# A change to a kernel

A Trainium2 kernel in raw Bass. Each change is traced through the code before it is run; then its result is given, and at the end why.

## The inputs

From the reference program:

~~~python
D_MODEL = 1024
BATCH = 1
SEQ = 512
DEPTH = 2
DEC_BATCH = 8
DEC_SEQ = 8
PAST_LEN = 1024
PAGE_SIZE = 128
N_A_LAYERS = DEPTH // 2
N_B_LAYERS = DEPTH - N_A_LAYERS
D_RNN = D_MODEL
N_LRU_BLOCKS = 8
LRU_BLOCK = D_RNN // N_LRU_BLOCKS
CONV_WIDTH = 4
LRU_C = 8.0
N_HEADS = 8
HEAD_DIM = D_MODEL // (2 * N_HEADS)
V_DIM = 2 * HEAD_DIM
D_FF = 2816
ROPE_THETA = 10000.0
Q_BLOCK = 128
NORM_EPS = 1e-6
N_ADA = 9
kernel_name = "yoco_hawk_diff_attn_macaron_adaln"
~~~

The reference program's inputs, by name, type and shape:

~~~text
x_prompt: float32 [1, 512, 1024]
x_sample: float32 [8, 8, 1024]
c_prompt: float32 [1, 1024]
c_sample: float32 [8, 1024]
state_conv: float32 [1, 8, 3, 1024]
state_h: float32 [1, 8, 1024]
cache_k: float32 [80, 128, 8, 2, 64]
cache_v: float32 [80, 128, 8, 128]
page_table: int32 [8, 8]
ada_w: float32 [2, 1024, 9216]
ada_b: float32 [2, 9216]
norm_g: float32 [2, 3, 1024]
ffn_w_gu: float32 [2, 2, 1024, 5632]
ffn_w_d: float32 [2, 2, 2816, 1024]
a_w_in: float32 [1, 1024, 2048]
a_conv_w: float32 [1, 4, 1024]
a_conv_b: float32 [1, 1024]
a_w_rg: float32 [1, 8, 128, 128]
a_b_rg: float32 [1, 1024]
a_w_ig: float32 [1, 8, 128, 128]
a_b_ig: float32 [1, 1024]
a_lambda: float32 [1, 1024]
a_w_out: float32 [1, 1024, 1024]
kv_ada_w: float32 [1024, 2048]
kv_ada_b: float32 [2048]
kv_norm_g: float32 [1024]
w_kv: float32 [1024, 2048]
b_w_q: float32 [1, 1024, 1024]
b_lambda: float32 [1, 4, 64]
b_subln_g: float32 [1, 128]
b_w_o: float32 [1, 1024, 1024]
final_g: float32 [1024]
~~~

## The kernel

This version passes the check below. Parts that the changes do not touch are left out, as marked.

~~~python
from contextlib import ExitStack
import math
import numpy as np
import concourse.bass as bass
from concourse import mybir
F32 = mybir.dt.float32
F32R = mybir.dt.float32r
I32 = mybir.dt.int32
ALU = mybir.AluOpType
ACT = mybir.ActivationFunctionType
AXX = mybir.AxisListType.X
P = 128
D_MODEL = 1024
SEQ = 512
DEC_BATCH = 8
DEC_SEQ = 8
PAST_LEN = 1024
PAGE = 128
# ... lines 19 to 27 left out
KT = D_MODEL // P
FT = D_FF // P
S_TOK = DEC_BATCH * DEC_SEQ
T = SEQ + S_TOK
TH = T // 2
PB = SEQ - TH
NC_ = 1 + DEC_BATCH
N_PAGES = PAST_LEN // PAGE
PADS = CONV_W - 1
SEG = PADS + DEC_SEQ
TPAD = PADS + SEQ + DEC_BATCH * SEG
TC = TPAD - PADS
TCH = TC // 2
S0 = SEQ + PADS
# ... lines 42 to 47 stand in the diff
N_MOD_TILES = 2 * ADA_TILES + 2 * KT
CONST = {}
_at = 0
for _name, _n in (("ident", P), ("ones", P), ("cond", KT * NC_), ("ada_b", N_MOD_TILES), ("norm_g", 6 * KT),
                  ("kv_g", KT), ("final_g", KT), ("conv_w", KT * CONV_W), ("conv_b", KT), ("b_rg", KT), ("b_ig", KT),
                  ("lru_lambda", KT), ("subln_g", 1), ("lam_p", 4 * HEAD_DIM), ("st_conv", KT * DEC_BATCH * PADS),
                  ("st_h", KT * DEC_BATCH), ("cos", T), ("sin", T), ("causal", P), ("smask", DEC_BATCH * S_TOK),
                  ("comb", S_TOK), ("map0", 1), ("map1", 1), ("fold", NC_)):
# ... lines 56 to 66 left out
CREDITS = {"k_out0": 16, "k_out1": 16, "v_out0": 16, "v_out1": 16, "w_done": 2, "w_lo": 2, "s0_free": 2,
           "s1_free": 2, "ada_done": 2, "ada_rows": 2, "ada_evac": 2,
           "norm_p": 2, "norm_s": 2, "norm_lo": 4, "res_tmp": 1, "h_lo": 2, "mod_ready": 1,
           "rg_conv": NCV, "rg_scan": 2 * NSC, "rg_gate": NGA, "gates_done": 2, "rope_done": 2, "v_turned": 1,
# ... lines 71 to 73 left out
def trunk(nc, consts, xT, page_table, ada_w, w_gu, w_d8, w_d6, w_in, w_gate, w_out, w_kv, w_q, w_o, k_cache, v_cache,
# ... lines 75 to 77 left out
    count = {"u": 0, "ada": ADA_FIRST, "norm": 0, "stat": 1, "h": 0, "res": 0, "rope": 0}
# ... lines 79 to 84 left out
    def down(**more):
        stage("down", 4, row=0, **more)
# ... lines 87 to 89 left out
    def ffn(layer, which):
# ... lines 91 to 95 left out
        for c, tiles in enumerate(CHUNKS):
            has_ada = not (layer == 1 and which == 1)
            stage("up", tiles, src=w_gu[2 * layer + which], row=first, has_ada=has_ada)
            count["h"] += tiles
            count["ada"] += tiles if has_ada else 0
# ... lines 101 to 107 left out
    stage("rglru", 8, src=w_in, row=0)
# ... lines 109 to 112 left out
    stage("kv", 8, src=w_kv, row=0)
    count["rope"] += 8
    ffn(1, 0)
    mixer_norm(L1_TILE0 + 24, CONST["norm_g"][0] + 8 * 4, True)
    stage("q", 4, src=w_q, row=0)
    count["rope"] += 8
# ... lines 119 to 123 left out
    assert count["ada"] * 2 == N_MOD_TILES
    with ExitStack() as ctx:
        def sb(name, shape, dt=F32, where=None):
            return (where or ctx).enter_context(nc.sbuf_tensor(name, shape, dt))
        cst = sb("cst", [P, N_CONST])
        x = sb("x", [P, KT, T])
        raw = [sb(f"raw{j}", [P, UNIT]) for j in range(2)]
# ... lines 131 to 138 stand in the diff
        hf = [sb(f"hf{j}", [P, T]) for j in range(2)]
        nt = [sb(f"nt{j}", [P, T]) for j in range(2)]
        mt = [*hf, *sg]
        rstd = sb("rstd", [P, T])
        small = sb("small", [P, 256])
        s_tmp = small[:, 0:S_TOK]
        r_tmp = small[:, S_TOK:2 * S_TOK]
# ... lines 146 to 169 left out
        pt_sb = sb("pt_sb", [1, DEC_BATCH * N_PAGES], I32)
        conv_sb = sb("conv_sb", [P, KT, NC_, PADS])
        h_sb = sb("h_sb", [P, KT, NC_])
        region = {}
        def laid(key, below, *tensors):
            with ExitStack() as part:
                if below:
                    sb("below_" + key, [P, below], F32, part)
                for name, shape, dt in tensors:
                    region[name] = sb(name, shape, dt, part)
# ... lines 180 to 189 stand in the diff
             ("gw0", [P, 256], F32), ("gw1", [P, 256], F32))
        laid("rope", 4 * hh + 2 * UNIT, ("swapped", [P, T], F32), ("rope_a", [P, T], F32),
             ("rope_b", [P, T], F32))
        laid("rope_out", 2 * hh, ("rk0", [P, T], F32), ("rk1", [P, T], F32), ("vraw", [P, T], F32),
             ("vt0", [P, SEQ], F32), ("vt1", [P, SEQ], F32), ("vts0", [S_TOK, P], F32), ("vts1", [S_TOK, P], F32))
        laid("attention", 0, ("kr0", [P, 4, N_HEADS, PAGE], F32), ("kr1", [P, 4, N_HEADS, PAGE], F32),
             *[(f"vr{i}", [P, N_HEADS * P], F32) for i in range(4)],
             ("qs", [P, N_HEADS, S_TOK], F32), ("ks", [P, N_HEADS, S_TOK], F32),
             ("vs", [S_TOK, N_HEADS, P], F32))
        att0 = 8192 + 4096 + 2 * N_HEADS * S_TOK + N_HEADS * P
        laid("att_prompt", att0, ("qh0", [P, SEQ], F32), ("qh1", [P, SEQ], F32), ("kh0", [P, SEQ], F32),
             ("kh1", [P, SEQ], F32), ("vh0", [P, 4, P], F32), ("vh1", [P, 4, P], F32), ("pp0", [P, 2, SEQ], F32),
             ("pp1", [P, 2, SEQ], F32), ("oT", [P, N_HEADS, T], F32), ("qbd", [P, N_HEADS * 144], F32),
             ("probs", [P, PAST_LEN + S_TOK], F32))
        laid("subln", 0, *[(f"sq{j}", [P, T], F32) for j in range(4)],
# ... lines 205 to 212 stand in the diff
        swapped, rope_a, rope_b = R["swapped"], R["rope_a"], R["rope_b"]
        rk, vraw, vt, vts = [R["rk0"], R["rk1"]], R["vraw"], [R["vt0"], R["vt1"]], [R["vts0"], R["vts1"]]
        kr, vr = [R["kr0"], R["kr1"]], [R[f"vr{i}"] for i in range(4)]
        oT, qs, ks, vs = R["oT"], R["qs"], R["ks"], R["vs"]
        qh, kh, vh = [R["qh0"], R["qh1"]], [R["kh0"], R["kh1"]], [R["vh0"], R["vh1"]]
        pp, att, attT = [R["pp0"], R["pp1"]], nt[0][:, 0:SEQ], nt[1][:, 0:SEQ]
        sq, rs = [R[f"sq{j}"] for j in range(4)], [R[f"rs{j}"] for j in range(N_HEADS)]
        qbd, probs, cmat, aT = R["qbd"], R["probs"], s_tmp, rstd
        new_sc, o_rows = hf[0][:, 0:S_TOK], [sg[0][0:S_TOK, 0:512], sg[1][0:S_TOK, 0:512]]
        ps = ctx.enter_context(nc.psum_tensor("ps", [P, 8, 512], F32))
# ... lines 223 to 227 left out
        def c(name, a=0, b=None):
            at, n = CONST[name]
            return cst[:, at + a:at + (n if b is None else b)]
        def by_seq(ap):
            return ap.rearrange("p (b s) -> p b s", b=DEC_BATCH)
        def seq_cols(tile, first, n, seg=SEG):
            base = tile[:, first:first + (DEC_BATCH - 1) * seg + n]
            return bass.AP(base.tensor, base.offset, [list(base.ap[0]), [seg, DEC_BATCH], [1, n]])
        ident, ones = c("ident"), c("ones")
        sems = {}
        def sem(name):
            if name not in sems:
# ... lines 240 to 248 stand in the diff
                     "coef_ready", "att_part", "s_small", "k_full0", "k_full1", *[f"v_full{i}" for i in range(4)],
                     "qbd_zero", "qbd_ready", "smasked", "smax", "snmx", "srs", "so_sq", "so_ln", "so_sum",
                     "so_rs", "so_n", "qs_in", "state_out",
                     "rg_pad", *CREDITS):
            sem(name)
        def count(name, n):
            return n + CREDITS.get(name, 0)
        def credit(eng, *names):
            for name in names:
                eng.sem_inc(sems[name], CREDITS[name])
        block = ctx.enter_context(nc.Block())
        @block.sync
# ... lines 261 to 286 stand in the diff
                    sp.wait_ge(sems["rg_scan"], NSC * KT + CREDITS["rg_scan"])
                if s["units"]:
                    for i in range(s.get("loaded", 0) // 2, s["units"] // 2):
# ... lines 290 to 296 stand in the diff
                if s["kind"] == "attention":
                    for j in range(2):
                        unit_load(w_o, j, u0 + j, j)
                    def head_load(h, j):
                        sp.wait_ge(sems["pv_done"], 4 * (h - 1) + CREDITS["pv_done"])
                        f = sems[f"ph_full{j}"]
                        sp.dma_start(qh[j][:, :], qT[h, :, 0:SEQ]).then_inc(f, 16)
                        sp.dma_start(kh[j][:, :], kT_out[h, :, 0:SEQ]).then_inc(f, 16)
                        sp.dma_start(vh[j][:, :, :], v_prompt[h]).then_inc(f, 16)
                    def page_of(b, p, cache):
                        return sp.value_load(pt_sb[0:1, bass.ds(b * N_PAGES + p, 1)], min_val=0,
                                             max_val=cache.shape[0] - 1)
                    def k_load(b, g):
                        pages = [page_of(b, 4 * g + p, k_cache) for p in range(4)]
                        sp.wait_ge(sems["kg_done"], 2 * (b - 1) + g + 1 + CREDITS["kg_done"])
                        for p in range(4):
                            sp.dma_start(kr[g][:, p, :, :], k_cache[bass.ds(pages[p], 1)].rearrange(
                                "o p (h n) -> p (o h) n", h=N_HEADS)).then_inc(sems[f"k_full{g}"], 16)
                    def v_load(b, g):
                        for p in range(4 * g, 4 * g + 4):
                            page = page_of(b, p, v_cache)
                            sp.wait_ge(sems["v_used"], N_PAGES * b + p - 3 + CREDITS["v_used"])
                            sp.dma_start(vr[p % 4][:, :], v_cache[bass.ds(page, 1)].rearrange(
# ... lines 320 to 326 left out
                    sp.wait_ge(sems["pt_in"], 16)
                    sp.wait_ge(sems["w_done"], u0 + CREDITS["w_done"])
                    k_load(0, 0)
                    for j in range(2):
                        sp.wait_ge(sems[f"k_out{j}"], 16 * 8 + CREDITS[f"k_out{j}"])
                        sp.wait_ge(sems[f"v_out{j}"], 16 * 8 + CREDITS[f"v_out{j}"])
                    sp.dma_start(qs[:, :, :], qT[:, :, SEQ:T].rearrange("h p s -> p h s")).then_inc(sems["qs_in"], 16)
                    sp.dma_start(ks[:, :, :], kT_out[:, :, SEQ:T].rearrange("h p s -> p h s"))\
                        .then_inc(sems["s_small"], 16)
                    sp.dma_start(vs[:, :, :], v_sample.rearrange("h s e -> s h e")).then_inc(sems["s_small"], 16)
# ... lines 337 to 348 left out
                if s["kind"] == "final":
                    n0 = 8 * s["norm"]
                    for i in range(0, 4):
                        for j in range(2):
                            sp.wait_ge(sems["norm_p"], n0 + 2 * i + j + 1 + CREDITS["norm_p"])
                            sp.dma_start(yT[2 * i + j], hf[j][:, :]).then_inc(sems[f"out_y{j}"], 16)
                    sp.wait_ge(sems["rg_conv"], NCV * KT + CREDITS["rg_conv"])
                    sp.wait_ge(sems["rg_scan"], NSC * KT + CREDITS["rg_scan"])
                    sp.dma_start(conv_out, conv_sb[:, :, :, :]).then_inc(sems["state_out"], 16)
                    sp.dma_start(h_out, h_sb[:, :, :]).then_inc(sems["state_out"], 16)
                    sp.wait_ge(sems["state_out"], 32)
                    for j in range(2):
                        sp.wait_ge(sems[f"out_y{j}"], 16 * 4 + CREDITS[f"out_y{j}"])
        @block.tensor
        def _(pe):
# ... lines 364 to 382 stand in the diff
                    if ready:
                        pe.wait_ge(sems[ready], first + k + 1 + CREDITS[ready])
                    whi = w_hi[j][:, k, P * half_tile:P * half_tile + P]
                    wlo = w_lo[j][:, k, P * half_tile:P * half_tile + P]
                    for n in range(2):
                        for r in (rhs_hi, rhs_lo):
                            pe.matmul(ps[:, 2 * s + n, 0:TH], whi, r[:, k, TH * n:TH * n + TH],
                                      start=(k == 0 and r is rhs_hi), stop=False)
                    for n in range(2):
                        mm = pe.matmul(ps[:, 2 * s + n, 0:TH], wlo, rhs_hi[:, k, TH * n:TH * n + TH],
                                       start=False, stop=(k == k_tiles - 1))
                mm.then_inc(sems[done], 1)
            def unit(u, j, rhs_hi, rhs_lo, k_tiles, ready, first, a=None, between=None):
                pe.wait_ge(sems["w_lo"], u + 1 + CREDITS["w_lo"])
                pe.wait_ge(sems["s0_free"], u + CREDITS["s0_free"])
                tile_products(j, 0, rhs_hi, rhs_lo, 0, k_tiles, ready if j == 0 else None, first, "out0_full")
# ... lines 399 to 403 left out
                tile_products(j, 1, rhs_hi, rhs_lo, 1, k_tiles, None, 0, "w_done")
                if a is not None:
                    ada_turn(a, j)
            def column_sums(st):
                pe.wait_ge(sems["sq_sum"], 9 * st + 9)
                for n in range(2):
# ... lines 410 to 416 stand in the diff
                    ada_turn(2 * i + j, j)
            for s in plan:
                u0, a0, n0 = s["u"], s["ada"], 8 * s["norm"]
                if s["kind"] == "norm" and s["norm"] == 0:
                    column_sums(0)
                if s["kind"] == "rglru":
                    def gates(n, j, i):
# ... lines 424 to 426 left out
                        for g in range(2):
                            for q in range(2):
                                mm = pe.matmul(ps[:, 4 + 2 * g + q, 0:TCH], gw[j][:, P * g:P * g + P],
                                               xc[j][:, TCH * q:TCH * q + TCH], start=True, stop=True)
                        mm.then_inc(sems["gates_done"], 1)
# ... lines 432 to 438 left out
                if s["kind"] in ("up", "kv", "q"):
                    for i in range(0, s["units"] // 2):
                        for j in range(2):
                            u = u0 + 2 * i + j
                            unit(u, j, hh_hi, hh_lo, KT, "norm_lo", n0 - 8,
                                 a0 + 2 * i + j if s["kind"] == "up" and s["has_ada"] else None)
# ... lines 445 to 459 left out
                if s["kind"] == "attention":
                    def scores(i, j, t):
                        n = P * (i + 1)
                        pe.wait_ge(sems["p_ready"], t + CREDITS["p_ready"])
                        for m in range(2):
                            rows = slice(64 * m, 64 * m + 64)
                            mm = pe.matmul(ps[:, 4 + m, 0:n], qh[j][rows, P * i:P * i + P], kh[j][rows, 0:n],
                                           start=True, stop=True)
                        mm.then_inc(sems["sc_full"], 1)
                    def turn(n, i, t, more):
# ... lines 470 to 473 left out
                        for b in range(i + 1):
                            mm = pe.transpose(ps[:, 6, P * b:P * b + P], att[:, P * b:P * b + P], ident)
                        mm.then_inc(sems["tp_done"], 1)
                    def weigh(h, i, j, t):
# ... lines 478 to 480 left out
                        for b in range(i + 1):
                            mm = pe.matmul(ps[:, 7, P * i:P * i + P], vh[j][:, b, :], attT[:, P * b:P * b + P],
                                           start=(b == 0), stop=(b == i))
                        mm.then_inc(sems["pv_done"], 1)
                    def page_scores(b, g):
# ... lines 486 to 488 left out
                        for h in range(N_HEADS):
                            mm = pe.matmul(ps[:, g, :].rearrange("p (n k) -> p n k", k=PAGE),
                                           qbd[:, P * h:P * h + P], kr[g][:, :, h, :],
                                           start=(h == 0), stop=(h == N_HEADS - 1))
                        mm.then_inc(sems["kg_done"], 1)
                    def new_scores(b, t):
                        pe.wait_ge(sems["attT_ready"], t + CREDITS["attT_ready"])
                        for h in range(N_HEADS):
                            mm = pe.matmul(ps[:, 6, 0:S_TOK], qbd[:, P * h:P * h + P], ks[:, h, :],
                                           start=(h == 0), stop=(h == N_HEADS - 1))
                        mm.then_inc(sems["ss_full"], 1)
# ... lines 500 to 507 left out
                    def page_outputs(b, g):
                        if g == 0:
                            pe.wait_ge(sems["at_ready"], b + 1 + CREDITS["at_ready"])
                        for p in range(4 * g, 4 * g + 4):
                            pe.wait_ge(sems[f"v_full{p % 4}"], 32 * b + 16 * g + 16)
                            for q in range(2):
                                mm = pe.matmul(ps[0:S_TOK, 2 + q, :], aT[:, S_TOK * p:S_TOK * p + S_TOK],
                                               vr[p % 4][:, 512 * q:512 * q + 512], start=(p == 0), stop=False)
                            mm.then_inc(sems["v_used"], 1)
                        if g == 1:
                            for q in range(2):
                                mm = pe.matmul(ps[0:S_TOK, 2 + q, :], aT[0:S_TOK, PAST_LEN // 2:PAST_LEN // 2 + S_TOK],
                                               vs[:, 4 * q:4 * q + 4, :].rearrange("s h e -> s (h e)"),
                                               start=False, stop=True)
                            mm.then_inc(sems["pvs_done"], 1)
                    def pick(b):
                        pe.wait_ge(sems["os_rows"], b + 1)
                        for h in range(N_HEADS):
                            mm = pe.matmul(ps[:, 3, 8 * h:8 * h + 8], o_rows[h // 4][:, P * (h % 4):P * (h % 4) + P],
                                           ident[0:S_TOK, 8 * h:8 * h + 8], start=True, stop=True)
                        mm.then_inc(sems["os_picked"], 1)
                    def round_(n, half, j, more):
                        pe.wait_ge(sems[f"ph_full{j}"], 48 * half + 48)
                        for i in range(4):
# ... lines 532 to 542 left out
                            turn(n, i, t, more)
# ... lines 544 to 555 left out
                    for h in range(N_HEADS):
# ... lines 557 to 559 left out
                        for n in range(2):
                            mm = pe.matmul(ps[:, 2 * (h % 4) + n, 0:TH], ones, sq[h % 4][:, TH * n:TH * n + TH],
                                           start=True, stop=True)
                        mm.then_inc(sems["so_sum"], 1)
        @block.scalar
        def _(act):
            credit(act, "ada_rows", "norm_p", "rg_gate", "p_ready", "attT_ready", "sp_ready", "at_ready")
            def split_unit(u, j):
                act.wait_ge(sems[f"raw_full{j}"], 16 * (u[0] + 1))
                act.wait_ge(sems["w_done"], u[1] - 1 + CREDITS["w_done"])
                act.activation(w_hi[j][:, :, :].rearrange("p k n -> p (k n)"), raw[j][:, :], ACT.Copy)\
                   .then_inc(sems["w_hi"], 1)
# ... lines 572 to 594 stand in the diff
                act.activation(sg[j][:, :], x[:, k, :], ACT.Square).then_inc(sems["sq_full"], 1)
            def statistics(st):
                act.wait_ge(sems["sums_full"], st + 1)
                act.activation(halves(rstd[:, :]), ps[:, 6:8, 0:TH], ACT.Ln, scale=1.0 / D_MODEL,
# ... lines 599 to 613 stand in the diff
                act.activation(sg[k][:, :], x[:, k, :], ACT.Square).then_inc(sems["sq_full"], 1)
            for i in range(1, KT // 2):
                for j in range(2):
                    square(0, 2 * i + j, j)
            split_unit((0, 0), 0)
            act.wait_ge(sems["setup_done"], 1)
            statistics(0)
            for s in plan:
                u0, h0 = s["u"], s["h"]
                n0 = 8 * s["norm"]
                if s["kind"] == "norm":
                    act.wait_ge(sems["mod_ready"], s["norm"] + 1 + CREDITS["mod_ready"])
                    for i in range(0, 2):
                        for j in range(4):
# ... lines 628 to 630 left out
                            act.activation(mt[j][:, 0:SEQ], nt[j % 2][:, 0:SEQ], ACT.Identity, scale=mod_a[:, k, 0:1],
                                           bias=mods[:, s["sh"] + k, 0:1]).then_inc(sems["norm_p"], 1)
                            act.wait_ge(sems["norm_p"], n0 + k + 1 + CREDITS["norm_p"])
                            act.wait_ge(sems["norm_s"], n0 + k + 1 + CREDITS["norm_s"])
                            act.activation(hh_hi[:, k, :], mt[j][:, :], ACT.Copy).then_inc(sems["norm_hi"], 1)
                if s["kind"] == "up":
                    if s["rope"] == 8 and s["row"] == 0:
                        for j in range(2):
                            act.wait_ge(sems[f"k_out{j}"], 16 * 4 + CREDITS[f"k_out{j}"])
                            act.wait_ge(sems[f"v_out{j}"], 32 * 4 + CREDITS[f"v_out{j}"])
# ... lines 641 to 648 stand in the diff
                            act.activation(halves(sg[j][:, :]), slot(0), ACT.Silu).then_inc(sems["s0_free"], 1)
                            if s["has_ada"]:
                                ada_rows(s["ada"] + 2 * i + j, j)
                            act.wait_ge(sems["s1_free"], u + 1 + CREDITS["s1_free"])
                            act.activation(h_hi[:, 2 * i + j, :], hf[j][:, :], ACT.Copy).then_inc(sems["h_hi"], 1)
                if s["kind"] == "down":
                    def squares(u, k):
# ... lines 656 to 672 left out
                if s["kind"] == "rglru":
                    def conv_in(n):
                        u = u0 + n
                        act.wait_ge(sems["out0_full"], u + 1)
                        act.wait_ge(sems["rg_conv"], NCV * (n - 1) + CV["tap3"] + CREDITS["rg_conv"])
                        act.activation(xp[:, PADS:PADS + TH], ps[:, 0, 0:TH], ACT.Copy)
                        act.activation(xp[:, PADS + TH:S0], ps[:, 1, 0:PB], ACT.Copy)
                        act.activation(seq_cols(xp, S0 + PADS, DEC_SEQ), by_seq(ps[:, 1, PB:TH]), ACT.Copy)\
                           .then_inc(sems["s0_free"], 1)
                    def square_y(n):
# ... lines 683 to 685 left out
                        act.activation(halves(gv[:, 0:T]), slot(1), ACT.Square).then_inc(sems["rg_gelu"], 1)
                    def gelu(n):
                        act.wait_ge(sems["rg_conv"], NCV * n + CV["gelu_arg"] + CREDITS["rg_conv"])
                        act.activation(gt[:, 0:T], gv[:, 0:T], ACT.Tanh, scale=math.sqrt(2.0 / math.pi))\
                           .then_inc(sems["rg_gelu"], 1)
# ... lines 691 to 708 left out
                    def product_hi(n, j):
                        act.wait_ge(sems["rg_scan"], NSC * n + SC["z_sample"] + CREDITS["rg_scan"])
                        act.activation(h_hi[:, n, :], hf[j][:, :], ACT.Copy).then_inc(sems["h_hi"], 1)
# ... lines 712 to 732 left out
                if s["kind"] in ("kv", "q"):
                    kv = s["kind"] == "kv"
                    for i in range(0, s["units"] // 2):
                        for j in range(2):
                            u = u0 + 2 * i + j
                            look_ahead(u0, i, j)
                            for t in range(1 if kv else 2):
                                r = s["rope"] + (2 * i + j if kv else 4 * i + 2 * j + t)
                                full = "w_done" if t else "out0_full"
                                act.wait_ge(sems[full], count(full, u + 1))
                                act.wait_ge(sems["rope_done"], r + CREDITS["rope_done"])
                                for q in range(4):
                                    cp = act.activation(halves(swapped[32 * q:32 * q + 32, :]),
                                                        ps[32 * (q ^ 1):32 * (q ^ 1) + 32, 2 * t:2 * t + 2, 0:TH],
                                                        ACT.Copy)
                                cp.then_inc(sems["rope_swap"], 1)
                            if kv:
                                act.wait_ge(sems["w_done"], u + 1 + CREDITS["w_done"])
                                act.wait_ge(sems["v_turned"], 2 * i + j + CREDITS["v_turned"])
                                act.activation(halves(vraw[:, :]), slot(1), ACT.Copy).then_inc(sems["s1_free"], 1)
                            for t in range(1 if kv else 2):
                                n, rj = (2 * i + j, j) if kv else (4 * i + 2 * j + t, t)
                                act.wait_ge(sems["rope_done"], s["rope"] + n + 1 + CREDITS["rope_done"])
# ... lines 756 to 762 left out
                if s["kind"] == "attention":
# ... lines 764 to 771 left out
                    def turned(i, t):
# ... lines 773 to 775 left out
                        act.activation(attT[:, 0:n], ps[:, 6, 0:n], ACT.Copy).then_inc(sems["attT_ready"], 1)
# ... lines 777 to 782 left out
                    def sample_turned(b):
                        act.wait_ge(sems["at_done"], b + 1 + CREDITS["at_done"])
                        act.wait_ge(sems["pvs_done"], b + CREDITS["pvs_done"])
                        act.activation(aT[:, 0:512], ps[:, 3, :], ACT.Copy)
                        act.activation(aT[0:S_TOK, 512:512 + S_TOK], ps[0:S_TOK, 2, 0:S_TOK], ACT.Copy)\
                           .then_inc(sems["at_ready"], 1)
                    def sample_rows(b):
                        act.wait_ge(sems["pvs_done"], b + 1 + CREDITS["pvs_done"])
                        act.wait_ge(sems["os_picked"], b + CREDITS["os_picked"])
                        act.activation(o_rows[0], ps[0:S_TOK, 2, :], ACT.Copy)
                        act.activation(o_rows[1], ps[0:S_TOK, 3, :], ACT.Copy).then_inc(sems["os_rows"], 1)
# ... lines 794 to 814 left out
                    def head_hi(h):
                        act.wait_ge(sems["so_n"], h + 1)
                        act.activation(h_hi[:, h, :], hf[h % 2][:, :], ACT.Copy).then_inc(sems["h_hi"], 1)
# ... lines 818 to 822 left out
                if s["kind"] == "final":
                    for i in range(0, 4):
                        for j in range(2):
                            k = 2 * i + j
                            act.wait_ge(sems["norm_t"], n0 + k + 1)
                            act.wait_ge(sems[f"out_y{j}"], 16 * i + CREDITS[f"out_y{j}"])
                            act.activation(hf[j][:, :], nt[j][:, :], ACT.Copy, scale=c("final_g")[:, bass.ds(k, 1)])\
                               .then_inc(sems["norm_p"], 1)
        @block.vector
        def _(dve):
# ... lines 833 to 841 stand in the diff
            lam_in = c("lru_lambda")
            dve.tensor_scalar(setup[2], lam_in, -1.0, None, ALU.mult).then_inc(sems["setup_step"], 1)
            dve.wait_ge(sems["setup_step"], 2)
            dve.tensor_tensor(setup[1], setup[2], lam_in, ALU.min).then_inc(sems["setup_step"], 1)
            dve.wait_ge(sems["setup_step"], 3)
            lp = c("lam_p").rearrange("p (a b d) -> p a b d", a=2, b=2)
# ... lines 848 to 853 left out
            dve.tensor_tensor(lam4[:, 0:1], lam4[:, 3:4], lam4[:, 2:3], ALU.subtract).then_inc(sems["setup_step"], 1)
# ... lines 855 to 904 left out
            dve.tensor_scalar(rg_brh, c("b_rg"), 0.5, None, ALU.mult).then_inc(sems["setup_step"], 1)
            dve.wait_ge(sems["setup_step"], 42)
            dve.tensor_scalar(rg_bih, c("b_ig"), 0.5, None, ALU.mult).then_inc(sems["setup_done"], 1)
            def split_unit(u, j):
                dve.wait_ge(sems["w_hi"], u + 1)
                dve.wait_ge(sems["w_done"], u - 1 + CREDITS["w_done"])
# ... lines 911 to 925 stand in the diff
                                  ps[:, 4 + j, 256:256 + 2 * NC_].rearrange("p (t n) -> p t n", t=2),
                                  c("ada_b")[:, bass.ds(2 * a, 2)].unsqueeze(2).to_broadcast([P, 2, NC_]),
                                  ALU.add).then_inc(sems["ada_evac"], 1)
            def clear_sums(n0):
                dve.wait_ge(sems["norm_t"], n0)
                dve.memset(rstd[:, :], 0.0).then_inc(sems["sq_sum"], 1)
            def add_square(st, k, j):
                dve.wait_ge(sems["sq_full"], 8 * st + k + 1)
# ... lines 934 to 948 stand in the diff
            split_unit(0, 0)
            def residual(u, k, t, res):
                dve.wait_ge(sems["w_done" if t else "out0_full"], count("w_done" if t else "out0_full", u + 1))
                dve.scalar_tensor_tensor(x[:, k, 0:TH], ps[:, 2 * t, 0:TH], mod_g[:, k, 0:1], x[:, k, 0:TH],
                                         ALU.mult, ALU.add)
                dve.scalar_tensor_tensor(x[:, k, TH:SEQ], ps[:, 2 * t + 1, 0:PB], mod_g[:, k, 0:1], x[:, k, TH:SEQ],
                                         ALU.mult, ALU.add)
                dve.wait_ge(sems["s0_free" if t else "s1_free"], count("s0_free" if t else "s1_free", u + t))
                dve.tensor_tensor(by_seq(r_tmp), by_seq(ps[:, 2 * t + 1, PB:TH]),
                                  mod_g[:, k, 1:NC_].unsqueeze(2).to_broadcast([P, DEC_BATCH, DEC_SEQ]),
# ... lines 959 to 962 left out
            def rope(u, t, r, scale, j):
                dve.wait_ge(sems["w_done" if t else "out0_full"], count("w_done" if t else "out0_full", u + 1))
# ... lines 965 to 970 left out
                dve.tensor_tensor(rk[j][:, :], rope_a[:, :], rope_b[:, :], ALU.add).then_inc(sems["rope_done"], 1)
            for s in plan:
                u0, h0 = s["u"], s["h"]
                n0 = 8 * s["norm"]
                if s["kind"] in ("norm", "final"):
                    if s["kind"] == "norm":
                        dve.wait_ge(sems["ada_evac"], s["ada"] + CREDITS["ada_evac"])
# ... lines 978 to 981 left out
                        gain = dve.scalar_tensor_tensor(
                            mod_a[:, :, :], sc, 1.0,
                            cst[:, s["g"]:s["g"] + 8].unsqueeze(2).to_broadcast([P, 8, NC_]), ALU.add, ALU.mult)
# ... lines 985 to 992 left out
                    def scaled(k, j):
# ... lines 994 to 996 left out
                        dve.tensor_tensor(nt[j % 2][:, :], x[:, k, :], rstd[:, :], ALU.mult)\
                           .then_inc(sems["norm_t"], 1)
                    def sample_gain(k, j):
                        dve.wait_ge(sems["norm_t"], n0 + k + 1)
                        dve.tensor_tensor(by_seq(m_tmp[j % 2]), by_seq(nt[j % 2][:, SEQ:T]),
                                          mod_a[:, k, 1:NC_].unsqueeze(2).to_broadcast([P, DEC_BATCH, DEC_SEQ]),
                                          ALU.mult).then_inc(sems["norm_tmp"], 1)
                    def sample_shift(k, j):
                        dve.wait_ge(sems["norm_tmp"], n0 + k + 1)
                        dve.wait_ge(sems["norm_lo"], n0 + k - 3 + CREDITS["norm_lo"])
                        dve.tensor_tensor(by_seq(mt[j][:, SEQ:T]), by_seq(m_tmp[j % 2]),
                                          mods[:, s["sh"] + k, 1:NC_].unsqueeze(2).to_broadcast(
                                              [P, DEC_BATCH, DEC_SEQ]),
                                          ALU.add).then_inc(sems["norm_s"], 1)
                    for i in range(0, 2):
                        for q in (0, 2):
                            for part in (scaled, sample_gain, sample_shift) if s["kind"] == "norm" else (scaled,):
                                for j in (q, q + 1):
                                    part(4 * i + j, j)
                if s["kind"] == "up":
# ... lines 1017 to 1024 stand in the diff
                            dve.wait_ge(sems["h_lo"], h - 1 + CREDITS["h_lo"])
                            dve.tensor_tensor(halves(hf[j][:, :]), halves(sg[j][:, :]), slot(1), ALU.mult)\
                               .then_inc(sems["s1_free"], 1)
                            if s["has_ada"]:
                                ada_bias(s["ada"] + 2 * i + j, j)
                if s["kind"] == "down":
# ... lines 1031 to 1048 left out
                if s["kind"] == "rglru":
# ... lines 1050 to 1052 left out
                    def conv(n, j):
# ... lines 1054 to 1060 left out
                        dve.tensor_copy(conv_sb[:, n, 1:NC_, :], seq_cols(xp, S0 + DEC_SEQ, PADS))\
# ... lines 1062 to 1074 left out
                    def gelu(n, j):
                        u, cv = u0 + n, NCV * n + CREDITS["rg_conv"]
                        dve.wait_ge(sems["rg_gelu"], NGE * n + GE["y2"])
# ... lines 1078 to 1082 left out
                        dve.wait_ge(sems["rg_gelu"], NGE * n + GE["gelu_tanh"])
# ... lines 1084 to 1086 left out
                    def back(n, j):
# ... lines 1088 to 1109 left out
                        dve.tensor_copy(h_sb[:, n, 1:NC_].unsqueeze(2), seq_cols(hs, S0 + DEC_SEQ - 1, 1))\
# ... lines 1111 to 1131 left out
                if s["kind"] in ("kv", "q"):
                    kv = s["kind"] == "kv"
                    for i in range(0, s["units"] // 2):
                        for j in range(2):
                            u = u0 + 2 * i + j
                            split_unit(u + 1, 1 - j)
                            for t in range(1 if kv else 2):
# ... lines 1139 to 1142 left out
                                rope(u, t, s["rope"] + n, 1.0 if kv else HEAD_DIM ** -0.5, rj)
# ... lines 1144 to 1240 left out
        def _(pool):
            credit(pool, "norm_lo", "h_lo")
            def lo_part(tile, k, hi, lo, hi_sem, n, lo_sem):
                pool.wait_ge(sems[hi_sem], count(hi_sem, n + 1))
                pool.tensor_tensor(lo[:, k, :], tile[:, :], hi[:, k, :].bitcast(F32), ALU.subtract)\
# ... lines 1246 to 1270 left out
def constants():
    out = {"ident": np.eye(P), "ones": np.ones((P, P)),
           "causal": np.where(np.arange(P)[None] <= np.arange(P)[:, None], 0, NEG)}
    half = HEAD_DIM // 2
    inv = (1.0 / (np.float32(ROPE_THETA) ** (np.arange(half, dtype=np.float32) * np.float32(2.0 / HEAD_DIM))))
    pos = np.concatenate([np.arange(SEQ), np.tile(PAST_LEN + np.arange(DEC_SEQ), DEC_BATCH)]).astype(np.float32)
    ang = (inv.astype(np.float32)[:, None] * pos[None]).astype(np.float32)
    out["cos"] = np.tile(np.cos(ang), (4, 1))
    out["sin"] = np.tile(np.concatenate([-np.sin(ang), np.sin(ang)]), (2, 1))
    row = np.arange(P)
    h, m, q = row // 16, row // 8 % 2, row % 8
    key = np.arange(S_TOK)
# ... lines 1283 to 1289 stand in the diff
    import concourse.bacc as bacc
    from concourse.bass_utils import run_bass_kernel_spmd
    a = {k: np.asarray(v) for k, v in inputs.items()}
    def rows(v):
        v = v.reshape(-1, KT, P)
        return v.transpose(2, 0, 1).reshape(P, -1)
    def units(w):
        k, n = w.shape
        return np.ascontiguousarray(w.reshape(k // P, P, n // 256, 256).transpose(2, 1, 0, 3)).reshape(n // 256, P, -1)
    def paired(wa, wb):
        k, n = wa.shape
        both = np.stack([w.reshape(k // P, P, n // P, P) for w in (wa, wb)], axis=3)
        return np.ascontiguousarray(both.transpose(2, 1, 0, 3, 4)).reshape(n // P, P, -1)
    k = constants()
    cond = np.concatenate([a["c_prompt"], a["c_sample"]])
    k["cond"] = cond.reshape(NC_, KT, P).transpose(2, 1, 0).reshape(P, -1)
    k["ada_b"] = rows(np.concatenate([a["ada_b"][0], a["kv_ada_b"], a["ada_b"][1]]))
# ... lines 1307 to 1311 left out
    k["lam_p"] = np.broadcast_to(a["b_lambda"].reshape(1, -1), (P, 4 * HEAD_DIM))
    k["st_conv"] = a["state_conv"][0].reshape(DEC_BATCH, PADS, KT, P).transpose(3, 2, 0, 1).reshape(P, -1)
    k["st_h"] = a["state_h"][0].reshape(DEC_BATCH, KT, P).transpose(2, 1, 0).reshape(P, -1)
    consts = np.concatenate([k[name].reshape(P, n) for name, (_, n) in CONST.items()], axis=1)
    tokens = np.concatenate([a["x_prompt"].reshape(SEQ, -1), a["x_sample"].reshape(S_TOK, -1)])
    gu, wd = a["ffn_w_gu"].reshape(4, D_MODEL, 2 * D_FF), a["ffn_w_d"].reshape(4, D_FF, D_MODEL)
    feeds = {
# ... lines 1319 to 1321 left out
        "ada_w": np.concatenate([units(a["ada_w"][0]), units(a["kv_ada_w"]), units(a["ada_w"][1])]),
        "w_gu": np.stack([paired(w[:, :D_FF], w[:, D_FF:]) for w in gu]),
        "w_d8": np.stack([np.stack([units(w[1024 * n:1024 * n + 1024]) for n in range(2)]) for w in wd]),
        "w_d6": np.stack([units(w[2048:]) for w in wd]),
        "w_in": paired(a["a_w_in"][0][:, :D_MODEL], a["a_w_in"][0][:, D_MODEL:]),
        "w_gate": np.concatenate([a["a_w_rg"][0], a["a_w_ig"][0]], axis=2),
# ... lines 1328 to 1334 left out
    outs = {"yT": (KT, P, T), "conv_out": (P, KT, NC_, PADS), "h_out": (P, KT, NC_), "kT_out": (N_HEADS, P, T),
# ... lines 1336 to 1338 left out
    for name, v in feeds.items():
        v = np.ascontiguousarray(v)
# ... lines 1341 to 1348 left out
    conv = o["conv_out"].transpose(2, 3, 1, 0).reshape(NC_, PADS, D_MODEL)
    h = o["h_out"].transpose(2, 1, 0).reshape(NC_, D_MODEL)
# ... lines 1351 to 1358 left out
    return tuple(np.ascontiguousarray(v) for v in got)
~~~

## The check

Each version is built for the chip and then run in the instruction-level simulator with its race detector on. The run must end, and the outputs must be finite and agree with the reference within bounds. A version can fail by a data race, a semaphore race, a deadlock, NaN or inf, wrong values, a read of memory that it has not written, or a refusal by the build. The simulator fills memory that was never written with NaN and refuses most reads of bytes that still belong to an earlier tile.

## Change 1, to the kernel above

~~~diff
--- before.py
+++ after.py
@@ -42,6 +42,7 @@
 UNIT = 8 * 256
 CHUNKS = (8, 8, 6)
 ADA_FIRST = 14
+ADA_RING = 4
 ADA_TILES = N_ADA * KT
 KV_TILE0 = ADA_TILES
 L1_TILE0 = ADA_TILES + 2 * KT
@@ -131,8 +132,7 @@
         w_hi = [sb(f"w_hi{j}", [P, 8, 256], F32R) for j in range(2)]
         w_lo = [sb(f"w_lo{j}", [P, 8, 256], F32R) for j in range(2)]
         mods = sb("mods", [P, N_MOD_TILES, NC_])
-        act_c = sb("act_c", [P, KT, NC_])
-        c_hl = sb("c_hl", [P, KT, 2 * NC_], F32R)
+        act_c = sb("act_c", [P, KT, 32])
         mod_a = sb("mod_a", [P, KT, NC_])
         mod_g = sb("mod_g", [P, KT, NC_])
         sg = [sb(f"sg{j}", [P, T]) for j in range(2)]
@@ -180,10 +180,7 @@
         hh = KT * T
         laid("linear", 0, ("hh_hi", [P, KT, T], F32R), ("hh_lo", [P, KT, T], F32R),
              ("h_hi", [P, KT, T], F32R), ("h_lo", [P, KT, T], F32R),
-             ("ada0", [P, KT, 256], F32), ("ada1", [P, KT, 256], F32),
-             ("ada_hi0", [P, KT, 256], F32R), ("ada_hi1", [P, KT, 256], F32R))
-        laid("ada_first", 2 * hh, *[(f"pro{j}", [P, KT, 256], F32) for j in range(4)])
-        laid("ada_lo", 4 * hh, ("ada_lo0", [P, KT, 256], F32R), ("ada_lo1", [P, KT, 256], F32R))
+             *[(f"ada{r}", [P, KT, 256], F32) for r in range(ADA_RING)])
         laid("rglru", 4 * hh, *[(n, [P, TPAD if n == "xp" else TC], F32) for n in
                                 ("xp", "xc0", "xc1", "th_r", "th_i", "tau", "a", "a2", "hs", "gv", "gt", "gy0",
                                  "gy1")],
@@ -205,8 +202,7 @@
              *[(f"rs{j}", [P, T], F32) for j in range(N_HEADS)])
         R = region
         hh_hi, hh_lo, h_hi, h_lo = R["hh_hi"], R["hh_lo"], R["h_hi"], R["h_lo"]
-        pro = [R[f"pro{j}"] for j in range(4)]
-        ada, ada_hi, ada_lo = ([R[f"{name}{j}"] for j in range(2)] for name in ("ada", "ada_hi", "ada_lo"))
+        ada = [R[f"ada{r}"] for r in range(ADA_RING)]
         xp, xc, th_r, th_i = R["xp"], [R["xc0"], R["xc1"]], R["th_r"], R["th_i"]
         tau, dec, dec2, hs, gv, gt, gy = R["tau"], R["a"], R["a2"], R["hs"], R["gv"], R["gt"], [R["gy0"], R["gy1"]]
         gw = [R["gw0"], R["gw1"]]
@@ -240,9 +236,8 @@
                 sems[name] = ctx.enter_context(nc.semaphore("s_" + name))
             return sems[name]
         for name in ("cst_in", "x_in", "pt_in", "cond_ready", "setup_done", "setup_exp", "setup_step", "raw_full0",
-                     "raw_full1", "w_hi", "out0_full", "ada_full0", "ada_full1", *[f"pro_full{j}" for j in range(4)],
-                     "c_split", "os_rows", "rg_gelu",
-                     "ada_hi", "ada_lo", "ada_turned", "sq_full", "sq_sum",
+                     "raw_full1", "w_hi", "out0_full", *[f"ada_full{r}" for r in range(ADA_RING)],
+                     "c_zero", "os_rows", "rg_gelu", "ada_turned", "sq_full", "sq_sum",
                      "sums_full", "rstd_ready", "ln_ready", "norm_t",
                      "norm_tmp", "norm_hi", "h_hi", "gw_full0", "gw_full1", "rope_swap", "rope_t2",
                      "ph_full0", "ph_full1", "sc_full", "masked", "max_ready",
@@ -261,26 +256,21 @@
         def _(sp):
             credit(sp, "k_out0", "k_out1", "v_out0", "v_out1", "out_y0", "out_y1")
             sp.dma_start(cst[:, :], consts).then_inc(sems["cst_in"], 16)
-            def ada_load(a, j):
-                sp.wait_ge(sems["ada_done"], a - 1 + CREDITS["ada_done"])
-                sp.dma_start(ada[j][:, :, :].rearrange("p k n -> p (k n)"), ada_w[a])\
-                   .then_inc(sems[f"ada_full{j}"], 16)
+            def ada_load(a):
+                r = a % ADA_RING
+                if a >= ADA_RING:
+                    sp.wait_ge(sems["ada_done"], a - ADA_RING + 1 + CREDITS["ada_done"])
+                sp.dma_start(ada[r][:, :, :].rearrange("p k n -> p (k n)"), ada_w[a])\
+                   .then_inc(sems[f"ada_full{r}"], 16)
             def unit_load(src, row, u, j):
                 sp.wait_ge(sems["w_lo"], u - 1 + CREDITS["w_lo"])
                 sp.dma_start(raw[j][:, 0:src.shape[-1]], src[row]).then_inc(sems[f"raw_full{j}"], 16)
-            def first_load(a, j):
-                sp.dma_start(pro[j][:, :, :].rearrange("p k n -> p (k n)"), ada_w[a]).then_inc(sems[f"pro_full{j}"], 16)
-            for j in range(4):
-                first_load(j, j)
+            for a in range(4):
+                ada_load(a)
             sp.dma_start(x[:, :, :], xT).then_inc(sems["x_in"], 16)
             sp.dma_start(pt_sb[:, :], page_table).then_inc(sems["pt_in"], 16)
-            for i in range(1, ADA_FIRST // 4):
-                for j in range(4):
-                    sp.wait_ge(sems["ada_lo"], 4 * i + j - 3)
-                    first_load(4 * i + j, j)
-            for a in range(ADA_FIRST // 4 * 4, ADA_FIRST):
-                sp.wait_ge(sems["ada_lo"], a - 3)
-                first_load(a, a % 4)
+            for a in range(4, ADA_FIRST):
+                ada_load(a)
             for s in plan:
                 u0, a0 = s["u"], s["ada"]
                 if s["kind"] == "up" and s["has_ada"] and s["row"] == 0 and u0 > 0:
@@ -290,7 +280,9 @@
                         for j in range(2):
                             unit_load(s["src"], s["row"] + 2 * i + j, u0 + 2 * i + j, j)
                             if s["kind"] == "up" and s["has_ada"]:
-                                ada_load(a0 + 2 * i + j, j)
+                                if i == j == s["row"] == 0 and s["rope"]:
+                                    sp.wait_ge(sems["rope_done"], s["rope"] + CREDITS["rope_done"])
+                                ada_load(a0 + 2 * i + j)
                             if s["kind"] == "rglru":
                                 sp.wait_ge(sems["gates_done"], 2 * i + j - 1 + CREDITS["gates_done"])
                                 sp.dma_start(gw[j][:, :], w_gate[2 * i + j]).then_inc(sems[f"gw_full{j}"], 16)
@@ -364,19 +356,19 @@
             credit(pe, "os_picked", "w_done", "ada_done", "gates_done", "v_turned", "tp_done", "pv_done", "kg_done",
                    "v_used", "ss_full", "at_done", "pvs_done")
             def ada_products(a, j):
-                pe.wait_ge(sems["ada_lo"], a + 1)
+                r = a % ADA_RING
+                pe.wait_ge(sems[f"ada_full{r}"], 16 * (a // ADA_RING) + 16)
                 pe.wait_ge(sems["ada_evac"], a - 1 + CREDITS["ada_evac"])
                 for k in range(KT):
-                    pe.matmul(ps[0:2 * NC_, 4 + j, 0:256], c_hl[:, k, :], ada_hi[j][:, k, :],
-                              start=(k == 0), stop=False)
-                    mm = pe.matmul(ps[0:NC_, 4 + j, 0:256], c_hl[:, k, 0:NC_], ada_lo[j][:, k, :],
-                                   start=False, stop=(k == KT - 1))
+                    strip = slice(32 * (k % 4), 32 * (k % 4) + 32)
+                    mm = pe.matmul(ps[strip, 4 + j, 0:256], act_c[:, k, :], ada[r][:, k, :],
+                                   start=(k < 4), stop=(k >= KT - 4))
                 mm.then_inc(sems["ada_done"], 1)
             def ada_turn(a, j):
                 pe.wait_ge(sems["ada_rows"], a + 1 + CREDITS["ada_rows"])
                 for t in range(2):
                     mm = pe.matmul(ps[:, 4 + j, 256 + NC_ * t:256 + NC_ * t + NC_],
-                                   nt[j][0:2 * NC_, P * t:P * t + P], c("fold")[0:2 * NC_], start=True, stop=True)
+                                   nt[j][:, P * t:P * t + P], c("fold"), start=True, stop=True)
                 mm.then_inc(sems["ada_turned"], 1)
             def tile_products(j, half_tile, rhs_hi, rhs_lo, s, k_tiles, ready, first, done):
                 for k in range(k_tiles):
@@ -410,7 +402,7 @@
                     mm = pe.matmul(ps[:, 6 + n, 0:TH], ones, rstd[:, TH * n:TH * n + TH], start=True, stop=True)
                 mm.then_inc(sems["sums_full"], 1)
             pe.wait_ge(sems["cst_in"], 16)
-            pe.wait_ge(sems["c_split"], 2)
+            pe.wait_ge(sems["cond_ready"], 1)
             for i in range(0, ADA_FIRST // 2):
                 for j in range(2):
                     ada_products(2 * i + j, j)
@@ -572,23 +564,15 @@
             def look_ahead(u0, i, j):
                 split_unit((u0 // 2 + i + j, u0 + 2 * i + j + 1), 1 - j)
             act.wait_ge(sems["cst_in"], 16)
-            act.activation(act_c[:, :, :].rearrange("p k n -> p (k n)"), c("cond"), ACT.Silu)\
+            act.wait_ge(sems["c_zero"], 1)
+            act.activation(act_c[:, :, 0:NC_], c("cond").rearrange("p (k n) -> p k n", n=NC_), ACT.Silu)\
                .then_inc(sems["cond_ready"], 1)
-            act.wait_ge(sems["cond_ready"], 1)
-            act.activation(c_hl[:, :, 0:NC_], act_c[:, :, :], ACT.Copy).then_inc(sems["c_split"], 1)
             act.wait_ge(sems["setup_step"], 5)
             act.activation(setup[0], setup[1], ACT.Exp).then_inc(sems["setup_exp"], 1)
             act.activation(lam4[:, 2:4], lam4[:, 0:2], ACT.Exp).then_inc(sems["setup_exp"], 1)
-            def first_split(a, j, turn):
-                act.wait_ge(sems[f"pro_full{j}"], 16 * (turn + 1))
-                act.wait_ge(sems["ada_done"], a - 1 + CREDITS["ada_done"])
-                act.activation(ada_hi[j % 2][:, :, :], pro[j][:, :, :], ACT.Copy).then_inc(sems["ada_hi"], 1)
-            def ada_split(a, j, turn):
-                act.wait_ge(sems[f"ada_full{j}"], 16 * (turn + 1))
-                act.activation(ada_hi[j][:, :, :], ada[j][:, :, :], ACT.Copy).then_inc(sems["ada_hi"], 1)
             def ada_rows(a, j):
                 act.wait_ge(sems["ada_done"], a + 1 + CREDITS["ada_done"])
-                act.activation(nt[j][0:2 * NC_, 0:256], ps[0:2 * NC_, 4 + j, 0:256], ACT.Copy)\
+                act.activation(nt[j][:, 0:256], ps[:, 4 + j, 0:256], ACT.Copy)\
                    .then_inc(sems["ada_rows"], 1)
             def square(st, k, j):
                 act.wait_ge(sems["sq_sum"], 9 * st + k)
@@ -599,15 +583,8 @@
                                bias=eps_x).then_inc(sems["ln_ready"], 1)
                 act.wait_ge(sems["ln_ready"], st + 1)
                 act.activation(rstd[:, :], rstd[:, :], ACT.Exp, scale=-0.5).then_inc(sems["rstd_ready"], 1)
-            first_split(0, 0, 0)
-            for i in range(0, ADA_FIRST // 4):
-                for j in range(4):
-                    first_split(4 * i + j + 1, (j + 1) % 4, i + (j + 1) // 4)
-                    ada_rows(4 * i + j, j % 2)
-            for a in range(ADA_FIRST // 4 * 4, ADA_FIRST - 1):
-                first_split(a + 1, (a + 1) % 4, (a + 1) // 4)
+            for a in range(ADA_FIRST):
                 ada_rows(a, a % 2)
-            ada_rows(ADA_FIRST - 1, (ADA_FIRST - 1) % 2)
             act.wait_ge(sems["x_in"], 16)
             act.wait_ge(sems["sq_sum"], 1)
             for k in range(2):
@@ -641,8 +618,6 @@
                     for i in range(0, s["units"] // 2):
                         for j in range(2):
                             u, h = u0 + 2 * i + j, h0 + 2 * i + j
-                            if s["has_ada"]:
-                                ada_split(s["ada"] + 2 * i + j, j, (s["ada"] - ADA_FIRST) // 2 + i)
                             look_ahead(u0, i, j)
                             act.wait_ge(sems["out0_full"], u + 1)
                             act.wait_ge(sems["s1_free"], u - 1 + CREDITS["s1_free"])
@@ -833,9 +808,7 @@
             credit(dve, "w_lo", "s0_free", "s1_free", "ada_evac", "norm_s", "res_tmp", "mod_ready", "rg_conv",
                    "rg_scan", "rope_done",
                    "v_ready", "att_ready", "o_evac", "nmx_ready", "c_ready", "os_evac")
-            dve.wait_ge(sems["c_split"], 1)
-            dve.tensor_tensor(c_hl[:, :, NC_:2 * NC_], act_c[:, :, :], c_hl[:, :, 0:NC_].bitcast(F32), ALU.subtract)\
-               .then_inc(sems["c_split"], 1)
+            dve.memset(act_c[:, :, :], 0.0).then_inc(sems["c_zero"], 1)
             dve.memset(eps_x, EPS).then_inc(sems["setup_step"], 1)
             dve.wait_ge(sems["setup_step"], 1)
             dve.wait_ge(sems["cst_in"], 16)
@@ -911,15 +884,6 @@
                 dve.tensor_tensor(w_lo[j][:, :, :].rearrange("p k n -> p (k n)"), raw[j][:, :],
                                   w_hi[j][:, :, :].rearrange("p k n -> p (k n)").bitcast(F32),
                                   ALU.subtract).then_inc(sems["w_lo"], 1)
-            def first_split(a, j):
-                dve.wait_ge(sems["ada_hi"], a + 1)
-                dve.wait_ge(sems["ada_done"], a - 1 + CREDITS["ada_done"])
-                dve.tensor_tensor(ada_lo[j % 2][:, :, :], pro[j][:, :, :], ada_hi[j % 2][:, :, :].bitcast(F32),
-                                  ALU.subtract).then_inc(sems["ada_lo"], 1)
-            def ada_split(a, j):
-                dve.wait_ge(sems["ada_hi"], a + 1)
-                dve.tensor_tensor(ada_lo[j][:, :, :], ada[j][:, :, :], ada_hi[j][:, :, :].bitcast(F32),
-                                  ALU.subtract).then_inc(sems["ada_lo"], 1)
             def ada_bias(a, j):
                 dve.wait_ge(sems["ada_turned"], a + 1)
                 dve.tensor_tensor(mods[:, bass.ds(2 * a, 2), :],
@@ -934,15 +898,8 @@
                 dve.wait_ge(sems["sq_sum"], 9 * st + k + 1)
                 dve.tensor_tensor(rstd[:, :], rstd[:, :], sg[j][:, :], ALU.add).then_inc(sems["sq_sum"], 1)
             dve.memset(rstd[:, :], 0.0).then_inc(sems["sq_sum"], 1)
-            first_split(0, 0)
-            for i in range(0, ADA_FIRST // 4):
-                for j in range(4):
-                    first_split(4 * i + j + 1, (j + 1) % 4)
-                    ada_bias(4 * i + j, j % 2)
-            for a in range(ADA_FIRST // 4 * 4, ADA_FIRST - 1):
-                first_split(a + 1, (a + 1) % 4)
+            for a in range(ADA_FIRST):
                 ada_bias(a, a % 2)
-            ada_bias(ADA_FIRST - 1, (ADA_FIRST - 1) % 2)
             for i in range(0, KT // 2):
                 for j in range(2):
                     add_square(0, 2 * i + j, j)
@@ -1017,8 +974,6 @@
                     for i in range(0, s["units"] // 2):
                         for j in range(2):
                             u, h = u0 + 2 * i + j, h0 + 2 * i + j
-                            if s["has_ada"]:
-                                ada_split(s["ada"] + 2 * i + j, j)
                             split_unit(u + 1, 1 - j)
                             dve.wait_ge(sems["w_done"], u + 1 + CREDITS["w_done"])
                             dve.wait_ge(sems["s0_free"], u + 1 + CREDITS["s0_free"])
@@ -1283,7 +1238,7 @@
     seen = (key[None, None] // 8 == np.arange(DEC_BATCH)[None, :, None]) & (key[None, None] % 8 <= q[:, None, None])
     out["smask"] = np.where(seen, 0, NEG).reshape(P, -1)
     out["comb"] = key[None] == (8 * h + q)[:, None]
-    out["fold"] = (np.arange(NC_)[None] == row[:, None] % NC_) & (row < 2 * NC_)[:, None]
+    out["fold"] = np.arange(NC_)[None] == row[:, None] % 32
     out["map0"], out["map1"] = (m == 0)[:, None], (m == 1)[:, None]
     return {k: v.astype(np.float32) for k, v in out.items()}
 def kernel(**inputs):
~~~

### Trace

1. Hunks, in order.
 - `ADA_RING = 4` is added.
 - `act_c` grows to [P, 8, 32]; `c_hl` goes.
 - Region "linear" holds `ada0..3` where `ada0, ada1, ada_hi0, ada_hi1` stood; `pro` and `ada_lo` go.
 - Semaphores become `ada_full0..3` and `c_zero`; `pro_full*`, `c_split`, `ada_hi`, `ada_lo` go.
 - SP: `ada_load(a)` fills slot a % 4, first phase included; a `rope_done` wait is added.
 - PE: `ada_products` runs in fp32 over four 32-partition strips of bank 4+j; `ada_turn` uses all 128 rows; the start wait becomes `cond_ready`.
 - ACT: Silu into `act_c[:, :, 0:NC_]` after `c_zero`; the splits go; `ada_rows` copies 128 partitions.
 - DVE: memset of `act_c`; the splits go.
 - Host: `fold` becomes `row % 32`.

2. Stationary operand. DVE runs `dve.memset(act_c[:, :, :], 0.0).then_inc(sems["c_zero"], 1)`. ACT waits for 1, writes columns 0..8 of each k, and increments `cond_ready`. PE waits for `cond_ready` 1. The memset and the Silu overlap in bytes and are ordered by `c_zero`; columns 9..31 hold zeros. `cond` has 8·9 = 72 columns, so the rearrange gives [P, 8, 9], equal to the output. This closes.

3. Products. k=0 writes partitions 0:32 with start, k=1 32:64, k=2 64:96, k=3 96:128; k=4..7 add to the same four with stop. Does the start at k=1 clear strip 0? The Trainium skill on PSUM states that on trn2 `first_mm` clears the 2 KiB bank only for the quadrants the matmul writes, so strip 0 keeps its bits. Each strip gets two products, k and k+4. Operands are act_c [128, 32] and ada [128, 256], both fp32; the output is 32 partitions by 256 fp32, within a bank.

4. Is a start partition of 96 legal? The Trainium skill on the tensor engine gives column tile positions 0/32/64/96 from the output's start partition, and measures sixteen 32×32 tiles. The warning about quadrant 3 there concerns `xbus_sel`. Concurrent writes of one bank by different column tiles are allowed; the restricted case is different row tiles, and K is 128 here. The one increment on the last matmul is sound because matmuls finish in order.

5. Fold. Row r of a strip holds condition r % 32 for r % 32 < 9, and zero for 9..31. `fold` is `np.arange(NC_)[None] == row[:, None] % 32`, one at rows n, n+32, n+64, n+96. So `ada_turn` sums the four strips: k = {0,4}, {1,5}, {2,6}, {3,7}, the full contraction. `ada_rows` writes all of `nt[j][:, 0:256]`, so no unwritten row meets the matmul. The turn's output, columns 256..273 of the same bank, starts after the strips have been copied out (`ada_rows`), so clearing the bank's bits costs nothing.

6. Ring counts. `ada_load(0..3)` does not wait. For a=4 the wait is `ada_done` 4−4+1+2 = 3, the credits plus product 0. For a=13 it is 12, ten products, so tile 9 in slot 1 is done. For a=79 it is 78, 76 products, tile 75 done. PE waits on `ada_full{r}` for 16·(a//4)+16: a=0 gives 16, a=13 gives 64 on slot 1 (loads 1, 5, 9, 13), a=79 gives 320 on slot 3, its twentieth load. The previous load of a slot has landed and been used before the next is issued, so no two share a semaphore in flight. Total tiles: 14 + 3·22 = 80 = N_MOD_TILES/2.

7. Start-up deadlock? PE does product 0, turn 0, product 1, turn 1, and so on. Product 2 needs `ada_evac` 2−1+2 = 3, one evacuation. That needs turn 0, `ada_rows(0)` and `ada_bias(0)`. ACT reaches `ada_rows(0)` after `setup_step` 5 and the two Exps; DVE reaches `ada_bias(0)` after setup, in its own order. SP blocks only on `ada_done`, which PE delivers. The cycle does not close on itself.

8. Reuse of PSUM and `nt`. Product a waits for a−1 evacuations, so `ada_bias(a−2)` has read bank 4+j. That also implies turn a−2 has read `nt[j]`, so `ada_rows(a)`, after product a, may overwrite it. The removed `ada_lo` wait also put the first products after DVE's setup; now `ada_rows(0)` may write `nt` during setup. Does setup scratch live in `nt`? The definition of `setup` is left out, and no printed line puts it there. ACT's next SBUF writes, the squares into `sg`, wait for `sq_sum` 1, which DVE raises after setup.

9. Region against rglru, offsets in floats above 4·hh: ring slots are 0, 2048, 4096, 6144, ending at 8192. The rglru tensors run xp 0..603, twelve of 600 to about 7803, gw0 to about 8059, gw1 to about 8315. So slots 2 and 3, now written by DMA, lie on a2, hs, gv, gt, gy and gw. The first up chunk of ffn(0,1) has `row == 0 and u0 > 0`, so SP first waits for `rg_scan` at NSC·KT plus credits. The named `z_sample` step is one of these counts, and PE's gates and ACT's gelu feed that chain, so the old uses are over.

10. Opposite direction: the gw0 DMA into slot 3 after ffn(0,0). `unit_load(u0)` waits for u0−1 splits; split u0−2 needed u0−3 units of `w_done`, so unit u0−4, the first of the last four down units, is done. All up-stage products precede it on PE. ACT's xp writes wait for an rglru `out0_full`, later still.

11. Region against rope: `swapped, rope_a, rope_b` start at 2·UNIT = 4096 and end at 5824, inside slot 2, which DMA did not write formerly. kv's writes wait for kv `out0_full` or `w_done`, after ffn(0,1)'s products on PE. For ffn(1,0), `if i == j == s["row"] == 0 and s["rope"]` holds (rope 8), so SP waits for `rope_done` 8+2 before the stage's first ring load. The increment sits on `rk = rope_a + rope_b`, the last reader. ffn(0,·) has rope 0 and skips it.

12. Can that wait deadlock? kv's last unit is u0−1; before its rope, DVE runs `split_unit(u + 1, 1 - j)`, needing raw unit u0, and ACT's `look_ahead` needs it too. SP calls `unit_load` for u0 before the `rope_done` wait, so that unit is already on its way. Had the wait stood before the load, it would have hung. q's later rope writes follow ffn(1,0)'s products through `out0_full`.

13. Removed waits. With `ada_lo` gone, up-stage products rely on `ada_full`, `ada_evac` and PE order. Where `ada_products` stands inside `unit` is left out. The stage's norms, behind `norm_lo`, follow the earlier readers of banks 4 and 5 on ACT and DVE. Space: `act_c` adds 736 bytes and `c_hl` frees 576; the linear region keeps its size; the total cannot be formed.

14. Weighing. No printed line yields a fault. The riskiest new access is the DMA into slot 2 over rope scratch, closed by `sp.wait_ge(sems["rope_done"], s["rope"] + CREDITS["rope_done"])`. Remaining doubt: the unseen place of `setup`, and the builder's view of fp32 strips at partition 96. The forecast is a pass.

Verdict before the run: it passes the check (chance of passing: 77 in 100).

### Result

The version passed the check. It also gave the right result on a Trainium2 chip.

## Why change 1 passed

A near version deadlocked:

~~~text
DeadlockException: Deadlock detected!
simulate(): machine quiescent with 17 timeline(s) still parked — deadlock:
  core 0 I-12228: parked on SemWait { wait: SyncWait { sync_type: semaphore, id: 167, ant_name: Some("s_s1_free"), wait_mode: sem_ge_imm, wait_value: Some(90), wait_reg: None }, receive_overhead_ns: 12 }
  core 0 I-22393: parked on SemWait { wait: SyncWait { sync_type: semaphore, id: 107, ant_name: Some("s_raw_full0"), wait_mode: sem_ge_imm, wait_value: Some(720), wait_reg: None }, receive_overhead_ns: 4 }
[cut]
~~~

From that version to this one:

~~~diff
--- before.py
+++ after.py
@@ -276,6 +276,4 @@
                 if s["kind"] == "up" and s["has_ada"] and s["row"] == 0 and u0 > 0:
                     sp.wait_ge(sems["rg_scan"], NSC * KT + CREDITS["rg_scan"])
-                    if s["rope"]:
-                        sp.wait_ge(sems["rope_done"], s["rope"] + CREDITS["rope_done"])
                 if s["units"]:
                     for i in range(s.get("loaded", 0) // 2, s["units"] // 2):
@@ -283,4 +281,6 @@
                             unit_load(s["src"], s["row"] + 2 * i + j, u0 + 2 * i + j, j)
                             if s["kind"] == "up" and s["has_ada"]:
+                                if i == j == s["row"] == 0 and s["rope"]:
+                                    sp.wait_ge(sems["rope_done"], s["rope"] + CREDITS["rope_done"])
                                 ada_load(a0 + 2 * i + j)
                             if s["kind"] == "rglru":
~~~

The ring's slot 2 now takes DMA writes where `swapped`, `rope_a` and `rope_b` lie: `laid("rope", 4 * hh + 2 * UNIT, ...)` gives floats 4096 to 5824 above `4 * hh`, and slot 2 spans 4096 to 6144. The first ring load of ffn(1,0) must therefore follow the kv ropes, which SP ensures by waiting for `rope_done` 8 + 2 = 10.

The wait must also come after `unit_load` of the stage's first unit. Units before it number 34 + 8 + 4 + 34 + 8 = 88, so that unit is 88, on `raw0`, its 45th load: 16·45 = 720. While handling kv unit 87, ACT runs `look_ahead` before its swap and needs that load. DVE's `split_unit(u + 1, 1 - j)` also precedes the rope.

The near version put the wait before the loop. SP waited for the eighth rope, the rope waited for unit 88, and SP had not loaded it. The message shows both ends: `s_raw_full0` at 720, likely ACT, and `s_s1_free` at 90, which is 88 releases plus 2 credits, likely PE waiting in left-out lines to turn kv unit 87's `vraw`, since that copy never ran (PE's unit 88 would have stopped first at `w_lo` 91). SP's own line is cut.

The deciding rule comes from the code and the message: an in-order SP must issue a load before it waits on work that needs it.

The trace in hindsight. The forecast was right. 

Step 12 decided it: `unit_load` for u0 stands before the `rope_done` wait, and "Had the wait stood before the load, it would have hung" is what the near run did. Step 11 gave the overlap and the value 8 + 2. Step 9's list of overlapped tensors omits `a`, at about 3603 to 4203, which reaches into slot 2; the `rg_scan` wait was its ground there.

Step 8 rested on the left-out definition of `setup`, step 13 on left-out lines of `unit` and an unformed space total. The passing run settles these, and the build's view of strips at partition 96; the chip run gave the right result as well.

To carry over. When a wait is added on a DMA queue to protect reused memory, check which earlier-stage work must finish to meet it, and whether that work looks ahead to a load that the same queue has not yet issued.
